# A change to a kernel

A Trainium2 kernel in Tile. Each change is traced through the code before it is run; then its result is given, and at the end why.

## The inputs

From the reference program:

~~~python
D_MODEL = 1024
BATCH = 1
SEQ = 512
DEPTH = 2
N_Q_HEADS = 8
N_KV_HEADS = 2
Q_PER_KV = N_Q_HEADS // N_KV_HEADS
HEAD_DIM = 64
WINDOW = 128
ATTN_BLOCK = 128
ATTN_Q_WIDTH = N_Q_HEADS * HEAD_DIM
ATTN_KV_WIDTH = N_KV_HEADS * HEAD_DIM
N_RET_HEADS = 8
RET_KEY_DIM = 32
RET_VAL_DIM = 64
RET_CHUNK = 128
RET_QK_WIDTH = N_RET_HEADS * RET_KEY_DIM
RET_V_WIDTH = N_RET_HEADS * RET_VAL_DIM
D_FF_DENSE = 2816
N_EXPERTS = 8
TOP_K = 2
D_FF_EXPERT = 1408
N_DENSE_LAYERS = (DEPTH + 1) // 2
N_MOE_LAYERS = DEPTH // 2
IN_SIZES = (ATTN_Q_WIDTH, ATTN_KV_WIDTH, ATTN_KV_WIDTH,
            RET_QK_WIDTH, RET_QK_WIDTH, RET_V_WIDTH, RET_V_WIDTH, RET_V_WIDTH,
            2 * D_MODEL)
IN_WIDTH = sum(IN_SIZES)
DEEPNORM_ALPHA = (2 * DEPTH) ** 0.25
DEEPNORM_BETA = (8 * DEPTH) ** -0.25
LN_EPS = 1e-5
GN_EPS = 1e-5
NEG_INF = -1e30
kernel_name = 'hybrid_swa_retention_moe_deepnorm'
~~~

The reference program's inputs, by name, type and shape:

~~~text
x: float32 [1, 512, 1024]
ln_emb_g: float32 [1024]
ln_emb_b: float32 [1024]
w_in: float32 [2, 1024, 4864]
b_gate: float32 [2, 2048]
sink_logits: float32 [2, 8]
decay_fwd: float32 [2, 8]
decay_bwd: float32 [2, 8]
w_o_attn: float32 [2, 512, 1024]
w_o_ret: float32 [2, 512, 1024]
w_out: float32 [2, 1024, 1024]
ln1_g: float32 [2, 1024]
ln1_b: float32 [2, 1024]
ffn_w1: float32 [1, 1024, 2816]
ffn_w3: float32 [1, 1024, 2816]
ffn_w2: float32 [1, 2816, 1024]
router_w: float32 [1, 1024, 8]
router_b: float32 [1, 8]
moe_w1: float32 [1, 8, 1024, 1408]
moe_w3: float32 [1, 8, 1024, 1408]
moe_w2: float32 [1, 8, 1408, 1024]
ln2_g: float32 [2, 1024]
ln2_b: float32 [2, 1024]
~~~

## The kernel

This version passes the check below. Parts that the changes do not touch are left out, as marked.

~~~python
import numpy as np
import concourse.bass as bass
import concourse.tile as tile
from concourse import mybir
F32 = mybir.dt.float32
F32R = mybir.dt.float32r
BF = mybir.dt.bfloat16
I32 = mybir.dt.int32
AF = mybir.ActivationFunctionType
OP = mybir.AluOpType
AX = mybir.AxisListType
S, D, DEPTH, T = 512, 1024, 2, 4
KT = D // 128
NE = 8
FE = 1408
NF = FE // 128
IN_ORDER = (0, 1, 2, 5, 6, 7, 8, 9, 10, 3, 4) + tuple(range(11, 19))
FSUB = ((0, 4), (4, 8), (8, 11))
MIX_CHUNKS = 27
FF_CHUNKS = NF + 6
ALPHA = (2 * DEPTH) ** 0.25
EPS = 1e-5
KSCALE = 32 ** -0.5
RAWS = 2
BIG = 1.0e30
POOL_COLS = 1024
ARMS = (0, 128, 256, 384, 448, 512)
def _kpm(w):
    k = w.shape[0] // 128
    return w.reshape(k, 128, w.shape[1]).transpose(1, 0, 2).reshape(128, -1)
def _head_perm():
    idx = []
    for i in range(4):
        idx += list(range(64 * i, 64 * i + 64)) + list(range(64 * (i + 4), 64 * (i + 4) + 64))
    return np.array(idx)
def _ff_chunks(w1, w3, w2):
    out = []
    for f in range(NF):
        c = slice(128 * f, 128 * f + 128)
        a = np.stack([w1[:, c], w3[:, c]], 1).reshape(D, 256)
        out.append(_kpm(a))
    for h in range(2):
        for a, b in FSUB:
            out.append(_kpm(w2[128 * a:128 * b, 512 * h:512 * h + 512]))
    return out
def _mix_chunks(w_in, w_oa, w_or, w_out):
    perm = _head_perm()
    w = np.concatenate([w_in[:, :512][:, perm], w_in[:, 512:]], 1)
    out = [_kpm(w[:, 256 * j:256 * j + 256]) for j in IN_ORDER]
    wo = np.concatenate([w_oa[perm], w_or], 0)
    out += [_kpm(wo[:, 256 * j:256 * j + 256]) for j in range(4)]
    for h in range(2):
        for kh in range(2):
            out.append(_kpm(w_out[512 * kh:512 * kh + 512, 512 * h:512 * h + 512]))
    return out
def chunk_widths():
    mix = [2048] * MIX_CHUNKS
    ff = [2048] * NF + [512 * (b - a) for _ in range(2) for a, b in FSUB]
    return mix + ff * 2 + mix + ff * NE
def pack(inp):
# ... lines 61 to 63 left out
    for h in range(2):
        c = slice(FE * h, FE * h + FE)
        parts += _ff_chunks(g['ffn_w1'][0][:, c], g['ffn_w3'][0][:, c], g['ffn_w2'][0][c])
    parts += _mix_chunks(g['w_in'][1], g['w_o_attn'][1], g['w_o_ret'][1], g['w_out'][1])
    for e in range(NE):
        parts += _ff_chunks(g['moe_w1'][0][e], g['moe_w3'][0][e], g['moe_w2'][0][e])
    wts = np.concatenate([p.ravel() for p in parts])
    lnv = np.stack([g['ln_emb_g'], g['ln_emb_b'],
                    g['ln1_g'][0], g['ln1_b'][0], g['ln2_g'][0], g['ln2_b'][0],
                    g['ln1_g'][1], g['ln1_b'][1], g['ln2_g'][1], g['ln2_b'][1]])
    bg = np.ascontiguousarray(g['b_gate'].reshape(DEPTH, 16, 128).transpose(2, 0, 1)).reshape(128, 32)
    rw = np.ascontiguousarray(_kpm(g['router_w'][0]))
    row = np.concatenate([g['sink_logits'].ravel(),
                          np.stack([g['decay_fwd'], g['decay_bwd']], 1).ravel(),
                          g['router_b'].ravel()])[None, :]
    return {'x': np.ascontiguousarray(g['x'][0]), 'wts': wts, 'lnv': lnv, 'bg': bg, 'rw': rw,
            'row': np.ascontiguousarray(row), 'cst': constants()}
CST = {}
def constants():
    p = np.arange(128)[:, None].astype(np.float64)
    cols, off = [], 0
    def add(name, a):
        nonlocal off
        a = np.asarray(a, np.float32)
        CST[name] = (off, a.shape[1])
        cols.append(a)
        off += a.shape[1]
    add('ident', np.eye(128))
    z = np.zeros((128, 30))
    z[:64, 14] = 1 / 64
    z[64:, 15] = 1 / 64
    add('zone', z)
    sel = np.zeros((128, 16))
    for r in range(16):
        sel[r, r] = 1
        sel[32 + r, r] = 1
    add('sel', sel)
    qs = np.zeros((128, 4))
    for i in range(4):
        qs[:64, i] = 2.0 ** (i + 1)
        qs[64:, i] = 2.0 ** (i + 5)
    add('qs', qs)
    add('misc', np.concatenate([np.full((128, 1), -0.5), np.full((128, 1), EPS), p, 127 - p], 1))
    add('sel4', p // 32 == np.arange(4)[None, :])
    add('iota8', np.tile(np.arange(8.0), (128, 4)))
    add('tri', (p < np.arange(128)[None, :]))
    add('tokid', np.concatenate([np.concatenate([p, p * 0 + 128.0 * t, p * 0 + 1], 1) for t in range(4)], 1))
    add('dump', 512 + p + 128 * np.arange(4)[None, :])
    q = np.arange(128)[:, None]
    kj = np.arange(384)[None, :]
    dist = np.abs(q - kj + 128)
    add('dist', np.where(dist <= 128, -8.0 * dist, -BIG))
    mm = np.arange(128)[None, :]
    add('dF', np.maximum(mm - p, 0))
    add('dB', np.maximum(p - mm, 0))
    add('mF', mm >= p)
    add('mB', p > mm)
    add('pos1', mm + 1 + 0 * p)
    add('posr', 128 - mm + 0 * p)
    add('bd', (p // 32) % 2 == mm // 64)
    add('iota', np.tile(np.arange(512.0) + 1, (128, 1)))
    return np.ascontiguousarray(np.concatenate(cols, 1))
constants()
CW = sum(n for _, n in CST.values())
PERSIST = ('ident', 'zone', 'sel', 'qs', 'misc', 'sel4', 'iota8', 'tri', 'tokid', 'dump')
PW = sum(CST[n][1] for n in PERSIST)
class Kern:
    def __init__(self, tc, args):
        self.tc, self.nc = tc, tc.nc
        self.x, self.wts, self.lnv, self.bg_d, self.rw_d, self.row_d, self.cst_d, self.out = args
        self.widths = chunk_widths()
        self.offs = np.concatenate([[0], np.cumsum([128 * w for w in self.widths])]).tolist()
        self.dma_next = 0
        self.depth = RAWS
        self.moe0 = 2 * MIX_CHUNKS + 2 * FF_CHUNKS
        self.side = []
        self.bank_i = 0
    def alloc(self, p, ps, dr):
        t = lambda n, s, d=F32: p.tile([128] + s, d, name=n)
# ... lines 143 to 151 left out
        self.mv = self.sm[:, 304:312].rearrange("p (t c) -> p t c", t=4)
        self.ve, self.rs = self.sm[:, 312:316], self.sm[:, 316:320]
        self.ps = [ps.tile([128, 512], F32, name=f'ps{i}') for i in range(8)]
        self.xd = dr.tile([S, D], F32, name='xd')
        self.pk = [dr.tile([256, S], F32, name=f'pk{j}') for j in range(4)]
        self.acc = [dr.tile([2 * S, 512], F32, name=f'acc{h}') for h in range(2)]
        a, r = self.A, self.RA
        self.VR = a[:, 0:2048].rearrange("p (t c) -> p t c", t=4)
        self.G = a[:, 2048:6144].rearrange("p (d i s) -> p d i s", d=2, i=4)
        self.GR = a[:, 0:4096].rearrange("p (m s) -> p m s", m=8)
        self.GA = a[:, 6144:10240].rearrange("p (m s) -> p m s", m=8)
        self.X = a[:, 6144:10240].rearrange("p (t c) -> p t c", t=4)
        self.TMP = a[:, 10240:17920]
        self.QP = r[:, 0:4096].rearrange("p (h s) -> p h s", h=8)
        self.KP = r[:, 4096:8192].rearrange("p (h s) -> p h s", h=8)
        self.ATH = r[:, 8192:10240].rearrange("p (i s) -> p i s", i=4)
        self.ATL = r[:, 10240:12288].rearrange("p (i s) -> p i s", i=4)
        self.QT = [r[:, 12288:12800], r[:, 12800:13312]]
        self.HH = r[:, 0:NF * 512].rearrange("p (f s) -> p f s", f=NF)
        self.HL = r[:, NF * 512:2 * NF * 512].rearrange("p (f s) -> p f s", f=NF)
# ... lines 172 to 186 left out
        self.RWP = r[:, 12288:13312].rearrange("p (k m) -> p k m", k=KT)
    def cs(self, name):
        o, n = CST[name]
        return self.cst[:, o:o + n]
    def load_const(self, dst, first, last):
        o = CST[first][0]
        n = CST[last][0] + CST[last][1] - o
        self.nc.sync.dma_start(dst[:, 0:n], self.cst_d[:, o:o + n])
    def raw_of(self, i):
        if i < self.moe0:
            return self.RAW[i % RAWS]
        return self.RAW2[(i - self.moe0) % len(self.RAW2)]
    def w_dma_to(self, n):
        while self.dma_next <= min(n, len(self.widths) - 1):
            i = self.dma_next
            w = self.widths[i]
            src = bass.AP(tensor=self.wts.tensor, offset=self.wts.offset + self.offs[i], ap=[[w, 128], [1, w]])
            if i == 0:
                for a in (0, 1024):
                    self.nc.sync.dma_start(self.raw_of(i)[:, a:a + 1024], src[:, a:a + 1024])
            else:
                self.nc.sync.dma_start(self.raw_of(i)[:, :w], src)
            self.dma_next += 1
    def w_split(self, i, pool=0):
# ... lines 211 to 215 left out
        for a in range(0, w, c):
            b = min(w, a + c)
            self.nc.scalar.copy(h[:, a:b], raw[:, a:b])
            m = max(a, min(b, w - pool))
            if m > a:
                self.nc.vector.tensor_sub(l[:, a:m], raw[:, a:m], h[:, a:m])
            if b > m:
                self.nc.gpsimd.tensor_sub(l[:, m:b], raw[:, m:b], h[:, m:b])
    def w_begin(self, i, pool=0):
        self.w_split(i + 1, pool)
        self.w_dma_to(i + 1 + self.depth)
    def w_view(self, i, k):
        w = self.widths[i]
        return (self.WH[i % 2][:, :w].rearrange("p (k c) -> p k c", k=k),
                self.WL[i % 2][:, :w].rearrange("p (k c) -> p k c", k=k))
    def mm3(self, out, ah, al, bh, bl, first, last):
        mm = self.nc.tensor.matmul
        mm(out, ah, bh, start=first, stop=False)
        mm(out, ah, bl, start=False, stop=False)
        mm(out, al, bh, start=False, stop=last)
    def bank(self, n):
        b = self.ps[self.bank_i % n]
        self.bank_i += 1
        return b
    def pump(self):
        while self.side:
            try:
                next(self.side[0])
                return
            except StopIteration:
                self.side.pop(0)
    def drain_side(self):
        while self.side:
            self.pump()
    def split_out(self, hi, lo, src):
        self.nc.scalar.copy(hi, src)
        self.nc.vector.tensor_sub(lo, src, hi)
    def ln_load(self, i, dst=None):
        dst = self.TMP if dst is None else dst
        self.ln_g, self.ln_b = dst[:, 0:1024], dst[:, 1024:2048]
        for j, o in ((2 * i, self.ln_g), (2 * i + 1, self.ln_b)):
            src = bass.AP(tensor=self.lnv.tensor, offset=self.lnv.offset + j * D, ap=[[0, 128], [1, D]])
            self.nc.sync.dma_start(o, src)
    def ln_stats(self, t, h):
        st = self.sm[:, 16 * t + 6 * h:16 * t + 6 * h + 6]
        self.nc.vector.bn_stats(st, self.X[:, t, 512 * h:512 * h + 512])
    def ln_prep(self, t, n=1):
        nc = self.nc
        for j in range(t, t + n):
            nc.vector.bn_aggr(self.mv[:, j, :], self.sm[:, 16 * j:16 * j + 12])
        nc.gpsimd.tensor_scalar(self.ve[:, t:t + n], self.mv[:, t:t + n, 1], EPS, None, op0=OP.add)
        nc.gpsimd.tensor_tensor(self.rs[:, t:t + n], self.ve[:, t:t + n], self.cs('misc')[:, 0:1].to_broadcast([128, n]), OP.pow)
    def ln_nm(self, t):
        self.nc.vector.scalar_tensor_tensor(self.ve[:, t:t + 1], self.mv[:, t, 0:1], -1.0, self.rs[:, t:t + 1],
                                            op0=OP.mult, op1=OP.mult)
    def ln_main(self, t, how='vv', w=512, nm_done=False):
        nc = self.nc
        mu, rs, nm = self.mv[:, t, 0:1], self.rs[:, t:t + 1], self.ve[:, t:t + 1]
        eng = {'v': nc.vector, 'p': nc.gpsimd}
        if how[0] == 'a' and not nm_done:
            self.ln_nm(t)
        for j, q in enumerate(range(0, D, w)):
            q = slice(q, q + w)
            x = self.X[:, t, q]
            if how[0] == 'a':
                nc.scalar.activation(x, x, AF.Identity, bias=nm, scale=rs)
                nc.vector.tensor_mul(x, x, self.ln_g[:, q])
                eng[how[1:][j % (len(how) - 1)]].tensor_add(x, x, self.ln_b[:, q])
            else:
                nc.vector.scalar_tensor_tensor(x, x, mu, self.ln_g[:, q], op0=OP.subtract, op1=OP.mult)
                nc.vector.scalar_tensor_tensor(x, x, rs, self.ln_b[:, q], op0=OP.mult, op1=OP.add)
    def x_transpose(self, t, banks):
        nc = self.nc
        ident = self.cs('ident')
        for h in range(2):
            b = banks[h]
            for k in range(4):
                nc.tensor.transpose(b[:, 128 * k:128 * k + 128], self.X[:, t, 512 * h + 128 * k:512 * h + 128 * k + 128], ident)
            self.split_out(self.XH[:, 4 * h:4 * h + 4, 128 * t:128 * t + 128],
                           self.XL[:, 4 * h:4 * h + 4, 128 * t:128 * t + 128], b.rearrange("p (k c) -> p k c", k=4))
    def x_spill(self, t):
        self.nc.sync.dma_start(self.xd[128 * t:128 * t + 128, :], self.X[:, t, :])
    def wst(self, i, m, b, tk=slice(0, S), mid=()):
        wh, wl = self.w_view(i, KT)
        c = slice(128 * m, 128 * m + 128)
        for k in range(KT):
            self.mm3(b[:, tk], wh[:, k, c], wl[:, k, c], self.XH[:, k, tk], self.XL[:, k, tk], k == 0, k == KT - 1)
            if k in mid:
                self.pump()
    def proj(self, i, nb, evac, mid=()):
        self.w_begin(i)
        for m in range(2):
            b = self.bank(nb)
            self.wst(i, m, b, mid=mid)
            evac(m, b)
            self.pump()
    def head(self, c0, ev0, ev1):
        bk = [self.ps[4 + j] for j in range(4)]
        lo, hi = slice(0, 256), slice(256, 512)
        for m in range(2):
            self.wst(c0, m, bk[m], lo)
        yield
        self.w_begin(c0)
        yield
        for m in range(2):
            self.wst(c0 + 1, m, bk[2 + m], lo)
        yield
        for n, ev in ((0, ev0), (1, ev1)):
            for m in range(2):
                self.wst(c0 + n, m, bk[2 * n + m], hi)
                if ev is ev0 or ev is ev1:
                    ev(m, bk[2 * n + m])
            if n == 0:
                self.w_begin(c0 + 1)
    def setup(self):
# ... lines 331 to 344 left out
        n = 2 * 8 + 2 * 2 * 8 + 8
        nc.sync.dma_start(self.rowt, bass.AP(tensor=self.row_d.tensor, offset=self.row_d.offset, ap=[[0, 128], [1, n]]))
        self.sink = self.rowt[:, 0:16]
        self.rb = self.rowt[:, 48:56]
# ... lines 349 to 352 left out
    def log_sigmoid(self):
# ... lines 354 to 356 left out
        ab, u, den, z, z2, acc = (w[:, j, :] for j in range(6))
        g = nc.gpsimd
        nc.scalar.activation(ab, d, AF.Abs)
        nc.scalar.activation(u, ab, AF.Exp, scale=-1.0)
# ... lines 361 to 376 left out
        g.tensor_tensor(t, self.lg.rearrange("p (a b) -> p a b", b=4),
                        self.cs('sel4')[:, None, :].to_broadcast([128, 8, 4]), OP.mult)
        g.tensor_add(t[:, :, 0:2], t[:, :, 0:2], t[:, :, 2:4])
        g.tensor_add(self.lgq[:, :, None], t[:, :, 0:1], t[:, :, 1:2])
    def emb(self, head):
        def trans(t, j):
            self.x_transpose(t, self.ps[2 * j:2 * j + 2])
            self.x_spill(t)
# ... lines 385 to 389 left out
        self.ln_nm(1)
        self.ln_main(0, 'avp', nm_done=True)
        self.ln_main(1, 'avp', nm_done=True)
        self.w_split(0, POOL_COLS)
        self.w_dma_to(RAWS)
# ... lines 395 to 402 left out
        self.ln_main(2, 'ap')
        self.ln_main(3, 'av')
        next(head)
        trans(2, 0)
        trans(3, 1)
        for _ in head:
            pass
        self.log_sigmoid()
    def attention(self, l):
        nc = self.nc
        tm = self.TMP
        P = [[tm[:, 1024 + 400 * (2 * s + g):1424 + 400 * (2 * s + g)] for g in range(2)] for s in range(3)]
        PT = [[tm[:, 3424 + 384 * (2 * s + g):3808 + 384 * (2 * s + g)] for g in range(2)] for s in range(2)]
        dist = tm[:, 4960:5344]
        ident = self.cs('ident')
        units = [(i, n) for i in range(4) for n in range(4)]
        sb, tb, obs = self.ps[3:5], self.ps[5:7], (self.ps[2], self.ps[7])
        vt = self.ps[5]
        for t in range(4):
            nc.tensor.transpose(vt[:, 128 * t:128 * t + 128], self.vat[:, 128 * t:128 * t + 128], ident)
        nc.vector.tensor_copy(self.VA.rearrange("p t c -> p (t c)"), vt)
        def keys(n):
            return max(n - 1, 0), min(n + 1, 3)
        def cols(u, g):
            o = 256 + 4 * (2 * (u % 2) + g)
            return (self.sm[:, o + j:o + j + 1] for j in range(4))
        def scores(u):
            i, n = units[u]
            j0, j1 = keys(n)
            w = 128 * (j1 - j0 + 1)
            c0 = 128 * (j0 - n + 1)
            qs, ks = slice(128 * n, 128 * n + 128), slice(128 * j0, 128 * j0 + w)
            for g in range(2):
                h = 4 * g + i
                r = slice(64 * g, 64 * g + 64)
                nc.tensor.matmul(sb[g][:, :w], self.QP[:, h, qs], self.KP[:, g, ks], start=True, stop=False)
                nc.tensor.matmul(sb[g][:, :w], self.QP[r, h, qs], self.KP[r, 2, ks], start=False, stop=True)
            for g in range(2):
                h = 4 * g + i
                p = P[u % 3][g]
                sk = self.sink[:, 8 * l + h:8 * l + h + 1]
                mx, ng, sm, ri = cols(u, g)
                nc.gpsimd.tensor_copy(p[:, 0:1], sk)
                nc.vector.tensor_tensor_reduce(p[:, 1:1 + w], sb[g][:, :w], dist[:, c0:c0 + w],
                                               0.125 * 2.0 ** -(h + 1), sk, OP.add, OP.max, mx)
                nc.vector.tensor_scalar(ng, mx, -1.0, None, op0=OP.mult)
                nc.scalar.activation(p[:, :1 + w], p[:, :1 + w], AF.Exp, bias=ng, accum_out=sm)
        def normalise(u):
            j0, j1 = keys(units[u][1])
            w = 128 * (j1 - j0 + 1)
            for g in range(2):
                mx, ng, sm, ri = cols(u, g)
                nc.vector.reciprocal(ri, sm)
            for g in range(2):
                mx, ng, sm, ri = cols(u, g)
                p = P[u % 3][g]
                nc.vector.tensor_scalar(p[:, 1:1 + w], p[:, 1:1 + w], ri, None, op0=OP.mult)
        def trans(u):
            i, n = units[u]
            j0, j1 = keys(n)
            w = 128 * (j1 - j0 + 1)
            for g in range(2):
                for j in range(j1 - j0 + 1):
                    nc.tensor.transpose(tb[g][:, 128 * j:128 * j + 128], P[u % 3][g][:, 1 + 128 * j:129 + 128 * j], ident)
            nc.scalar.copy(PT[u % 2][0][:, :w], tb[0][:, :w])
            nc.vector.tensor_copy(PT[u % 2][1][:, :w], tb[1][:, :w])
        def av(u):
            i, n = units[u]
            j0, j1 = keys(n)
            ob = obs[i % 2]
            for j in range(j0, j1 + 1):
                for g in range(2):
                    nc.tensor.matmul(ob[64 * g:64 * g + 64, 128 * n:128 * n + 128],
                                     self.VA[:, j, 64 * g:64 * g + 64],
                                     PT[u % 2][g][:, 128 * (j - j0):128 * (j - j0) + 128],
                                     start=(j == j0), stop=(j == j1))
            if n == 3:
                self.split_out(self.ATH[:, i, :], self.ATL[:, i, :], ob)
        U = len(units)
        for s in range(U + 3):
            if 1 <= s <= U:
                normalise(s - 1)
            if s >= 3:
                av(s - 3)
            if 2 <= s <= U + 1:
                trans(s - 2)
            if s < U:
                scores(s)
            yield
    def ret_tiles(self):
        tm = self.TMP
        self.r_cst = tm[:, 0:512].rearrange("p (a d s) -> p a d s", a=2, d=2)
        self.r_tab = tm[:, 512:2560].rearrange("p (h d s) -> p h d s", h=8, d=2)
        self.r_w = [tm[:, 2560 + 1024 * j:3584 + 1024 * j].rearrange("p (c d s) -> p c d s", c=4, d=2) for j in range(2)]
        self.r_k = tm[:, 2560:3584].rearrange("p (m s) -> p m s", m=2)
        self.r_qd = tm[:, 3584:4096].rearrange("p (m d s) -> p m d s", m=2, d=2)
        self.r_c2 = tm[:, 4096:4480]
        self.r_kd = tm[:, 4480:4496].rearrange("p (d h) -> p d h", d=2)
        self.r_gc = tm[:, 4496:4500].rearrange("p (d m) -> p d m", d=2)
        self.r_q = tm[:, 4608:6144].rearrange("p (m d c s) -> p m d c s", m=2, d=2, c=3)
        self.r_st = tm[:, 6144:7680].rearrange("p (d c m s) -> p d c m s", d=2, c=3, m=2)
        self.r_kt = self.A[:, 8192:9728].rearrange("p (d c f) -> p d c f", d=2, c=3)
    def ret_tables(self, l):
        nc = self.nc
        lgq = self.lgq.rearrange("p (l d m) -> p l d m", l=2, d=2)
        for d in range(2):
            pos = self.r_c2[:, 128 * d:128 * d + 128]
            for m in range(2):
                nc.scalar.activation(self.r_qd[:, m, d, :], pos, AF.Exp, scale=lgq[:, l, d, m:m + 1])
        for d in range(2):
            c = 16 * l + 8 * d
            nc.scalar.activation(self.r_kd[:, d, :], self.lg[:, c:c + 8], AF.Exp, scale=self.cs('misc')[:, 3 - d:4 - d])
        nc.scalar.activation(self.r_gc, lgq[:, l], AF.Exp, scale=128.0)
    def ev_qdec(self, m, b):
        for d in range(2):
            x = b[:, 128 - 128 * d:512 - 128 * d].rearrange("p (c s) -> p c s", c=3)
            self.nc.vector.tensor_tensor(self.r_q[:, m, d], x, self.r_qd[:, m, d, None, :].to_broadcast([128, 3, 128]), OP.mult)
    def retention(self, l):
        nc = self.nc
        tm = self.TMP
        sbk, yb, var = self.ps[3:5], self.ps[5:7], self.ps[7]
        zone, ident = self.cs('zone'), self.cs('ident')
        bd = self.r_c2[:, 256:384]
        def scores(h):
            for j in range(4):
                c = slice(128 * j, 128 * j + 128)
                nc.tensor.matmul(sbk[h % 2][:, c], self.KP[:, h, c], self.QP[:, h, c], start=True, stop=True)
            sv = sbk[h % 2].rearrange("p (c s) -> p c s", c=4)
            nc.vector.tensor_tensor(self.r_w[h % 2], sv[:, :, None, :].to_broadcast([128, 4, 2, 128]),
                                    self.r_tab[:, h, None].to_broadcast([128, 4, 2, 128]), OP.mult)
        def av(h):
            g = h % 2
            for j in range(4):
                w = self.r_w[g][:, j].rearrange("p d s -> p (d s)")
                nc.tensor.matmul(yb[j // 2][64 * g:64 * g + 64, 256 * (j % 2):256 * (j % 2) + 256],
                                 self.VR[:, j, 64 * h:64 * h + 64], w, start=j % 2 == 0, stop=False, skip_group_check=True)
        def cross(i):
            r = slice(64 * (i % 2), 64 * (i % 2) + 64)
            for d in range(2):
                for c in range(3):
                    j = c + 1 - d
                    o = 256 * (j % 2) + 128 * d
                    nc.tensor.matmul(yb[j // 2][:, o:o + 128], self.r_st[r, d, c, i // 2, :], self.r_q[r, i // 2, d, c, :],
                                     start=False, stop=True, skip_group_check=True)
        def silu(i):
            sq = tm[:, 512 * i:512 * i + 1024].rearrange("p (d s) -> p d s", d=2)
            for d, eng in ((0, nc.gpsimd), (1, nc.vector)):
                g = self.G[:, d, i, :]
                nc.scalar.activation(sq[:, d, :], g, AF.Sigmoid)
                eng.tensor_tensor(g, g, sq[:, d, :], OP.mult)
        def squares(i):
            sq = tm[:, 512 * i:512 * i + 1024].rearrange("p (d s) -> p d s", d=2)
            for hb in range(2):
                c = slice(256 * hb, 256 * hb + 256)
                y = yb[hb].rearrange("p (c d s) -> p d c s", c=2, d=2)
                nc.scalar.activation(sq[:, :, c].rearrange("p d (c s) -> p d c s", c=2), y, AF.Square)
                g = self.G[:, :, i, c].rearrange("p d (c s) -> p d c s", c=2)
                nc.vector.tensor_tensor(g, g, y, OP.mult)
        def variances(i):
            for d in range(2):
                q = 2 * i + d
                nc.tensor.matmul(var[0:16, :], zone[:, 14 - 2 * q:30 - 2 * q], tm[:, 512 * (i + d):512 * (i + d) + 512],
                                 start=(q == 0), stop=(q == 7))
        def k_trans(m):
            b = self.ps[7 - 2 * m]
            for j in range(4):
                nc.tensor.transpose(b[:, 128 * j:128 * j + 128], self.r_k[:, m, 128 * j:128 * j + 128], ident)
            bv = b.rearrange("p (c h e) -> p c h e", c=4, h=4)
            for d in range(2):
                nc.vector.tensor_tensor(
                    self.r_kt[:, d, :, 128 * m:128 * m + 128].rearrange("p c (h e) -> p c h e", h=4), bv[:, d:d + 3],
                    self.r_kd[:, d, None, 4 * m:4 * m + 4, None].to_broadcast([128, 3, 4, 32]), OP.mult)
        def kv(d, c, b):
            j = c + d
            for i in range(4):
                nc.tensor.matmul(b[64 * (i % 2):64 * (i % 2) + 64, 128 * (i // 2):128 * (i // 2) + 128],
                                 self.r_kt[:, d, c, 64 * i:64 * i + 64], self.VR[:, j, 128 * i:128 * i + 128],
                                 start=True, stop=True)
            nc.vector.tensor_tensor(self.r_st[:, d, c], b.rearrange("p (m s) -> p m s", m=2),
                                    bd[:, None, :].to_broadcast([128, 2, 128]), OP.mult)
        def state(d, c, c0):
            for m in range(2):
                nc.vector.scalar_tensor_tensor(self.r_st[:, d, c, m, :], self.r_st[:, d, c0, m, :], self.r_gc[:, d, m:m + 1],
                                               self.r_st[:, d, c, m, :], op0=OP.mult, op1=OP.add)
        for i in range(4):
            for h in (2 * i, 2 * i + 1):
                for d in range(2):
                    c = 16 * l + 8 * d + h
                    nc.scalar.activation(self.r_tab[:, h, d, :], self.r_cst[:, 0, d, :], AF.Exp, scale=self.lg[:, c:c + 1])
            t = self.r_tab[:, 2 * i:2 * i + 2]
            nc.gpsimd.tensor_tensor(t, t, self.r_cst[:, 1, None].to_broadcast([128, 2, 2, 128]), OP.mult)
            if i % 2:
                yield
        while not self.qk_ready:
            yield
        k_trans(0)
        yield
        k_trans(1)
        yield
        yield
        for c in range(3):
            kv(0, c, sbk[c % 2][:, 0:256])
            kv(1, 2 - c, yb[c % 2][:, 0:256])
            if c:
                state(0, c, c - 1)
                state(1, 2 - c, 3 - c)
            yield
        for s in range(9):
            if s >= 3 and s % 2:
                variances((s - 3) // 2)
            if s < 8:
                scores(s)
            if s >= 1:
                av(s - 1)
                if s % 2 == 0:
                    cross(s // 2 - 1)
                    squares(s // 2 - 1)
                else:
                    silu(s // 2)
            yield
        variances(3)
        v = nc.vector
        v16, vt, rt = tm[0:16, 2560:3072], tm[:, 3072:3136], tm[:, 3136:3200]
        rs = self.QT[0]
        nc.gpsimd.memset(rs[0:64, :].bitcast(F32), 0.0)
        nc.scalar.copy(v16, var[0:16, :])
        yield
        for t in range(4):
            nc.tensor.transpose(var[:, 16 * t:16 * t + 16], v16[:, 128 * t:128 * t + 128], ident[0:16, 0:16])
        v.tensor_scalar(vt, var[:, 0:64], EPS, None, op0=OP.add)
        nc.gpsimd.tensor_tensor(rt, vt, self.cs('misc')[:, 0:1].to_broadcast([128, 64]), OP.pow)
        for _ in range(8):
            yield
        for t in range(4):
            nc.tensor.transpose(var[0:16, 128 * t:128 * t + 128], rt[:, 16 * t:16 * t + 16], ident)
        v.tensor_copy(rs[0:16, :], var[0:16, :])
        v.tensor_sub(rs[32:48, :], var[0:16, :], rs[0:16, :])
        def selector(i):
            o = self.QT[1][0:64, 256 * (i % 2):256 * (i % 2) + 256].rearrange("p (c e) -> p c e", c=4)
            nc.gpsimd.tensor_copy(o, self.cs('sel')[0:64, 4 * i:4 * i + 4, None].to_broadcast([64, 4, 64]))
        selector(0)
        yield
        yield
        bk = [self.ps[5:7], self.ps[3:5]]
        for i in range(5):
            if i < 4:
                if i < 3:
                    selector(i + 1)
                for d in range(2):
                    c = 256 * (i % 2) + 128 * d
                    nc.tensor.matmul(bk[i % 2][d], self.QT[1][0:64, c:c + 128], rs[0:64, :], start=True, stop=True)
            if i >= 1:
                for d in range(2):
                    g = self.G[:, d, i - 1, :]
                    v.tensor_mul(g, g, bk[(i - 1) % 2][d])
                t = self.G[:, 0, i - 1, :]
                nc.gpsimd.tensor_add(t, t, self.G[:, 1, i - 1, :])
                nc.scalar.copy(self.QP[:, 2 * i - 2, :], t)
                nc.gpsimd.tensor_sub(self.KP[:, 2 * i - 2, :], t, self.QP[:, 2 * i - 2, :])
            yield
    def ev_q(self, j):
        nc = self.nc
        qs = self.cs('qs')
        def f(m, b):
            i = 2 * j + m
            for g in range(2):
                a = slice(64 * g, 64 * g + 64)
                z = slice(64 - 64 * g, 128 - 64 * g)
                h = 4 * g + i
                s = qs[a, i:i + 1]
                nc.scalar.activation(self.QP[a, h, :], b[a], AF.Copy, scale=s)
                nc.vector.scalar_tensor_tensor(self.QP[z, h, :], b[a], s, self.QP[a, h, :], op0=OP.mult, op1=OP.subtract)
        return f
    def mixer_head(self, base):
        return self.head(base, self.ev_q(0), self.ev_q(1))
    def mixer(self, l, base, nxt):
        nc = self.nc
        tm = self.TMP
        self.vat = tm[:, 0:512]
        self.VA = tm[:, 512:1024].rearrange("p (t c) -> p t c", t=4)
        self.load_const(tm[:, 4960:5344], 'dist', 'dist')
        cc = base + 2
        def ev_kv(m, b):
            if m == 0:
                for g in range(2):
                    a, z = slice(64 * g, 64 * g + 64), slice(64 - 64 * g, 128 - 64 * g)
                    nc.scalar.copy(self.KP[a, g, :], b[a])
                    nc.scalar.copy(self.KP[z, g, :], b[a])
                    nc.vector.tensor_sub(self.KP[a, 2, :], b[a], self.KP[a, g, :])
            else:
                nc.scalar.copy(self.vat, b)
        self.proj(cc, 3, ev_kv)
        cc += 1
        self.side = [self.attention(l)]
        for j in range(2):
            self.w_begin(cc)
            wh, wl = self.w_view(cc, KT)
            for t in range(4):
                b = self.bank(2)[:, 0:256]
                tk = slice(128 * t, 128 * t + 128)
                for k in range(KT):
                    self.mm3(b, self.XH[:, k, tk], self.XL[:, k, tk], wh[:, k, :], wl[:, k, :], k == 0, k == KT - 1)
                bv = b.rearrange("p (h e) -> p h e", h=4)
                mu = self.sm[:, 272 + 4 * t:276 + 4 * t]
                nc.vector.tensor_reduce(mu, bv, AX.X, OP.add)
                nc.vector.scalar_tensor_tensor(
                    self.VR[:, t, 256 * j:256 * j + 256].rearrange("p (h e) -> p h e", h=4),
                    mu[:, :, None].to_broadcast([128, 4, 64]), -1.0 / 64, bv, op0=OP.mult, op1=OP.add)
                self.pump()
            cc += 1
        for d in range(2):
            for j in range(2):
                def ev_g(m, b, d=d, j=j):
                    nc.vector.tensor_copy(self.G[:, d, 2 * j + m, :], b)
                self.proj(cc, 2, ev_g, mid=(3,))
                cc += 1
        self.drain_side()
        self.ret_tiles()
        self.load_const(self.r_c2, 'pos1', 'bd')
        self.load_const(tm[:, 0:512], 'dF', 'mB')
        self.ret_tables(l)
        self.qk_ready = False
        self.side = [self.retention(l)]
        def ev_qk(dst, rep, scale, pk):
            def f(m, b):
                if dst is self.QP:
                    self.ev_qdec(m, b)
                else:
                    nc.scalar.activation(self.r_k[:, m, :], b, AF.Copy, scale=scale)
                hi, lo = self.QT if m == 0 else (tm[:, 6144:6656].bitcast(F32R), tm[:, 6656:7168].bitcast(F32R))
                nc.scalar.activation(hi, b, AF.Copy, scale=scale)
                nc.vector.scalar_tensor_tensor(lo, b, scale, hi, op0=OP.mult, op1=OP.subtract)
# ... lines 735 to 739 left out
            return f
        self.proj(cc, 3, ev_qk(self.QP, (0, 0, 1, 1), 1.0, self.pk[0:2]))
        self.proj(cc + 1, 3, ev_qk(self.KP, (0, 1, 0, 1), KSCALE, self.pk[2:4]))
        cc += 2
        self.qk_ready = True
        self.pump()
        def ev_gate(dst, gi, j):
            def f(m, b):
                q = 2 * j + m
                c = 16 * l + 8 * gi + q
                nc.scalar.activation(dst[:, q, :], b, AF.Sigmoid, bias=self.bg[:, c:c + 1])
            return f
# ... lines 752 to 759 left out
        for j in range(4):
            self.w_begin(cc)
            wh, wl = self.w_view(cc, KT)
            for m in range(2):
                q = 2 * j + m
                c = slice(128 * m, 128 * m + 128)
                ba, br = self.bank(8), self.bank(8)
                for k in range(4):
                    self.mm3(ba, wh[:, k, c], wl[:, k, c], self.ATH[:, k, :], self.ATL[:, k, :], k == 0, k == 3)
                for k in range(4):
                    self.mm3(br, wh[:, 4 + k, c], wl[:, 4 + k, c], self.QP[:, 2 * k, :], self.KP[:, 2 * k, :], k == 0, k == 3)
                t1 = tm[:, 2048 + 1024 * (q % 2):2560 + 1024 * (q % 2)]
                t2 = tm[:, 2560 + 1024 * (q % 2):3072 + 1024 * (q % 2)]
                nc.vector.tensor_mul(t1, self.GA[:, q, :], ba)
                nc.vector.tensor_mul(t2, self.GR[:, q, :], br)
                nc.gpsimd.tensor_add(t1, t1, t2)
                self.split_out(self.XH[:, q, :], self.XL[:, q, :], t1)
            cc += 1
        for t in range(T):
            nc.sync.dma_start(self.X[:, t, :], self.xd[128 * t:128 * t + 128, :])
        def wo_mm(ch, t, b, kh):
            wh, wl = self.w_view(ch, 4)
            tk = slice(128 * t, 128 * t + 128)
            for k in range(4):
                kk = 4 * kh + k
                self.mm3(b, self.XH[:, kk, tk], self.XL[:, kk, tk], wh[:, k, :], wl[:, k, :],
                         kh == 0 and k == 0, kh == 1 and k == 3)
        self.tok_out([(cc, cc + 1), (cc + 2, cc + 3)], wo_mm, True, nxt, spill=l == 1, last=l == 1)
        assert cc + 4 == base + MIX_CHUNKS
    def tok_out(self, groups, mmf, first, nxt=None, spill=False, last=False):
        nc = self.nc
        def add(t, h, b):
            x = self.X[:, t, 512 * h:512 * h + 512]
            if first:
                nc.vector.scalar_tensor_tensor(x, x, ALPHA, b, op0=OP.mult, op1=OP.add)
            else:
                nc.vector.tensor_add(x, x, b)
            if nxt:
                self.ln_stats(t, h)
        def trans(t, j):
            self.x_transpose(t, self.ps[2 * j:2 * j + 2])
            if spill:
                self.x_spill(t)
        for h, chunks in enumerate(groups):
            bk = self.ps[4 * h:4 * h + 4]
            split = nxt and h == 1
            lead = chunks[:-2] if split else chunks
            for n, ch in enumerate(lead):
                self.w_begin(ch)
                for t in range(T):
                    mmf(ch, t, bk[t], n)
                    if n == len(chunks) - 1:
                        add(t, h, bk[t])
            if not split:
                continue
            n, a, b = len(lead), chunks[-2], chunks[-1]
            self.w_begin(a)
            mmf(a, 0, bk[0], n)
            mmf(b, 0, bk[0], n + 1)
            add(0, 1, bk[0])
            self.ln_prep(0)
            self.ln_main(0)
            mmf(a, 1, bk[1], n)
            mmf(b, 1, bk[1], n + 1)
            trans(0, 0)
            add(1, 1, bk[1])
            self.ln_prep(1)
            self.ln_main(1)
            mmf(a, 2, bk[2], n)
            mmf(a, 3, bk[3], n)
            trans(1, 1)
            self.w_begin(b)
            if last:
                self.w_dma_to(self.moe0 + 4)
            mmf(b, 2, bk[2], n + 1)
            add(2, 1, bk[2])
            self.ln_prep(2)
            mmf(b, 3, bk[3], n + 1)
            next(nxt)
            add(3, 1, bk[3])
            next(nxt)
            self.ln_prep(3)
# ... lines 842 to 850 left out
    def ev_ff(self, f, n=S):
        nc = self.nc
        st = {}
        def ev(m, b):
            if m == 0:
                g = st['g'] = self.FT[f % len(self.FT)][:, :n]
                nc.scalar.activation(g, b[:, :n], AF.Silu)
            else:
                g = st['g']
                nc.vector.tensor_mul(g, g, b[:, :n])
                self.split_out(self.HH[:, f, :n], self.HL[:, f, :n], g)
        return ev
    def zero_dump(self):
        z = self.TMP[:, 4928:5440]
        self.nc.gpsimd.memset(z, 0.0)
        for h in range(2):
            dv = self.acc[h][S:2 * S, :].rearrange("(r p) c -> p r c", p=128)
            self.nc.gpsimd.dma_start(dv, z[:, None, :].to_broadcast([128, 4, 512]))
    def ff_head(self, base):
        self.FT = [self.TMP[:, 2048 + 512 * j:2560 + 512 * j] for j in range(4)]
        return self.head(base, self.ev_ff(0), self.ev_ff(1))
    def ffn(self, base, nxt):
        cc = base
        self.ln_load(2)
        for hh in range(2):
            for f in range(2 if hh == 0 else 0, NF):
                self.proj(cc + f, 8, self.ev_ff(f))
            if hh == 0:
                self.zero_dump()
            cc += NF
            def mmf(ch, t, b, n):
                a, z = FSUB[n]
                wh, wl = self.w_view(ch, z - a)
                tk = slice(128 * t, 128 * t + 128)
                for f in range(a, z):
                    self.mm3(b, self.HH[:, f, tk], self.HL[:, f, tk], wh[:, f - a, :], wl[:, f - a, :],
                             f == 0, f == NF - 1)
            self.tok_out([(cc, cc + 1, cc + 2), (cc + 3, cc + 4, cc + 5)], mmf, hh == 0,
                         nxt if hh else None, spill=hh == 1)
            cc += 6
    def moe_consts(self):
        nc = self.nc
        rw = self.rw.rearrange("p (k e) -> p k e", k=KT)
        nc.vector.memset(self.RWP.rearrange("p k m -> p (k m)").bitcast(F32), 0.0)
        self.split_out(self.RWP[:, :, 0:8], self.RWP[:, :, 8:16], rw)
        nc.gpsimd.memset(self.ONE, 1.0)
        nc.gpsimd.tensor_copy(self.TRI, self.cs('tri'))
        for e in range(NE):
            nc.gpsimd.tensor_copy(self.TID[:, e, :, 0:3], self.cs('tokid').rearrange("p (t c) -> p t c", t=4))
        self.load_const(self.iota, 'iota', 'iota')
# ... lines 901 to 915 left out
            nc.tensor.transpose(self.lgt[:, 16 * t:16 * t + 16], lt[:, 128 * t:128 * t + 128], self.cs('ident')[0:16, 0:16])
    def routing(self):
# ... lines 918 to 936 left out
        AB = self.AB
# ... lines 938 to 972 left out
    def one_hots(self, e, eng):
        for t in range(4):
            eng.tensor_scalar(self.OHS[:, t, :], self.iota, self.rkm[:, t, e:e + 1], None, op0=OP.is_equal)
    def list_mm(self, e, b, c0, c1):
        for c in range(4):
            for t in range(4):
                self.nc.tensor.matmul(b[:, 6 * c + c0:6 * c + c1], self.OHS[:, t, 128 * c:128 * c + 128],
                                      self.TID[:, e, t, c0:c1], start=t == 0, stop=t == 3)
# ... lines 981 to 994 left out
    def list_gate(self, e, b):
        bv = b[:, 0:24].rearrange("p (c w) -> p c w", c=4)
        o = 4 * (e % 2)
        self.nc.vector.tensor_reduce(self.GS[:, o:o + 4], bv[:, :, 3:6], AX.X, OP.add)
    def gather(self, e, c):
        o = 4 * (e % 2) + c
        self.nc.gpsimd.indirect_dma_start(
            out=self.XG[:, c, :], out_offset=None, in_=self.xd[:, :],
            in_offset=bass.IndirectOffsetOnAxis(ap=self.LST[:, o:o + 1], axis=0))
    def gathers(self, e):
        nc, tc = self.nc, self.tc
        pool = mybir.EngineType.Pool
        val = nc.values_load(self.CAT[0:1, e:e + 1], engines=(pool,), min_val=0, max_val=len(ARMS) - 1)
        for k in tc.Switch({pool: val}, len(ARMS)):
            for c in range(1, -(-ARMS[k] // 128)):
                self.gather(e, c)
    def xg_transpose(self, c, banks):
        nc = self.nc
        ident = self.cs('ident')
        for h in range(2):
            b = banks[h]
            for k in range(4):
                o = 512 * h + 128 * k
                nc.tensor.transpose(b[:, 128 * k:128 * k + 128], self.XG[:, c, o:o + 128], ident)
            self.split_out(self.XH[:, 4 * h:4 * h + 4, 128 * c:128 * c + 128],
                           self.XL[:, 4 * h:4 * h + 4, 128 * c:128 * c + 128], b.rearrange("p (k c) -> p k c", k=4))
# ... lines 1021 to 1033 left out
    def next_list(self, e, b):
        if e + 1 < NE:
            self.list_mm(e + 1, b, 0, 6)
            self.list_tok(e + 1, b)
            self.list_gate(e + 1, b)
            self.gather(e + 1, 0)
            self.gathers(e + 1)
# ... lines 1041 to 1121 left out
    def g_transpose(self, a, z):
        nc = self.nc
        j = a // 4
        b = self.ps[3 + j % 2]
        for i in range(z - a):
            nc.tensor.transpose(b[:, 128 * i:128 * i + 128], self.GT[j % 2][:, 128 * i:128 * i + 128], self.cs('ident'))
        bv = b[:, :128 * (z - a)].rearrange("p (i s) -> p i s", i=z - a)
        self.split_out(self.HH[:, a:z, 0:128], self.HL[:, a:z, 0:128], bv)
    def stage1_weights(self, e, cc, n):
        self.bank_i = 0
        self.FT = self.GT
        for f in range(NF):
            self.w_begin(cc + f)
            ev = self.ev_ff(f, n)
            for m in range(2):
                b = self.bank(6)
                self.wst(cc + f, m, b, slice(0, n))
                ev(m, b)
            if f == 3:
                self.next_list(e, self.ps[7])
    def acc_init(self, t0, eng):
        nc = self.nc
        for t in (t0, t0 + 1):
            x = self.X[:, t, :]
            eng.mul(x, x, ALPHA)
            for h in range(2):
                nc.sync.dma_start(self.acc[h][128 * t:128 * t + 128, :], x[:, 512 * h:512 * h + 512])
    def moe(self):
        nc, tc = self.nc, self.tc
        self.depth = len(self.RAW2)
        self.w_dma_to(self.moe0 + self.depth)
        self.acc_init(2, nc.scalar)
        self.routing()
        self.xg_transpose(0, self.ps[0:2])
        self.gathers(0)
        vals = [nc.values_load(self.CAT[0:1, e:e + 1], min_val=0, max_val=len(ARMS) - 1) for e in range(NE)]
        for e in range(NE):
            for k in tc.Switch(vals[e], len(ARMS)):
                self.arm(e, ARMS[k])
    def final_load(self, h):
        for t in range(T):
            self.nc.sync.dma_start(self.XG[:, t, 512 * h:512 * h + 512], self.acc[h][128 * t:128 * t + 128, :])
    def final_stats(self, h):
        for t in range(T):
            self.ln_stats(t, h)
    def final_out(self, add=None):
        nc, v, g = self.nc, self.nc.vector, self.nc.gpsimd
        mv, rs, nm = self.mv, self.rs, self.ve
        a, z = slice(0, 704), slice(704, D)
        def right(t):
            x = self.X[:, t, z]
            nc.scalar.activation(x, x, AF.Identity, bias=nm[:, t:t + 1], scale=rs[:, t:t + 1])
            g.tensor_mul(x, x, self.ln_g[:, z])
            g.tensor_add(x, x, self.ln_b[:, z])
            if t == T - 1:
                nc.scalar.dma_start(self.out[128 * t:128 * t + 128, z], x)
        def left(t):
            x, mu, r = self.X[:, t, a], mv[:, t, 0:1], rs[:, t:t + 1]
            v.scalar_tensor_tensor(x, x, mu, self.ln_g[:, a], op0=OP.subtract, op1=OP.mult)
            v.scalar_tensor_tensor(x, x, r, self.ln_b[:, a], op0=OP.mult, op1=OP.add)
            if t == T - 1:
                nc.sync.dma_start(self.out[128 * t:128 * t + 128, a], x)
            else:
                nc.sync.dma_start(self.out[128 * t:128 * t + 128, :], self.X[:, t, :])
# ... lines 1186 to 1202 left out
    def place_slots(self, nch):
        for c in range(nch):
            self.nc.gpsimd.tensor_scalar(self.XH[:, c, :], self.iota, self.sm[:, 296 + c:297 + c], None, op0=OP.is_equal)
# ... lines 1206 to 1220 left out
        def add(t):
            x = self.X[:, t, 512:1024]
            nc.vector.tensor_add(x, x, bt[t])
        self.final_out(add)
    def body(self):
        self.setup()
        b1 = MIX_CHUNKS
        b2 = b1 + 2 * FF_CHUNKS
        self.emb(self.mixer_head(0))
        self.mixer(0, 0, self.ff_head(b1))
        self.ffn(b1, self.mixer_head(b2))
        self.mixer(1, b2, self.router_wrap())
        self.moe()
    def router_wrap(self):
        r = self.router_head()
        yield from r
def build(tc, args):
    with tc.tile_pool(name='sb', bufs=1) as p, \
            tc.tile_pool(name='ps', bufs=1, space=bass.MemoryType.PSUM) as ps, \
            tc.tile_pool(name='dr', bufs=1, space=bass.MemoryType.DRAM) as dr, \
            tc.manual_schedule():
        k = Kern(tc, args)
        k.alloc(p, ps, dr)
        k.body()
_NAMES = ('x', 'wts', 'lnv', 'bg', 'rw', 'row', 'cst')
def kernel(**inputs):
# ... lines 1247 to 1251 left out
    for name in _NAMES:
        a = packed[name]
        arrays[f"in_{name}_dram"] = a
        args.append(nc.dram_tensor(f"in_{name}_dram", a.shape, mybir.dt.from_np(a.dtype), kind="ExternalInput").ap())
    out = nc.dram_tensor("out_0_dram", (S, D), F32, kind="ExternalOutput").ap()
# ... lines 1257 to 1261 left out
~~~

## The check

Each version is built for the chip and then run in the instruction-level simulator with its race detector on. The run must end, and the outputs must be finite and agree with the reference within bounds. A version can fail by a data race, a semaphore race, a deadlock, NaN or inf, wrong values, a read of memory that it has not written, or a refusal by the build. The simulator fills memory that was never written with NaN and refuses most reads of bytes that still belong to an earlier tile. Tile gives a tile its slot at its first write; tiles of one tag take their slots in the order in which the code first writes them, while other ready work may be reordered; a deadlock over slots is found when the kernel is built. The race detector takes semaphore waits and drains, with what follows from them, as order. Queue order serves between TensorE's matmuls and transposes, except in the row-tile case below; on another engine it does not order a compute instruction's write after an earlier compute instruction's read, whatever the distance. It also counts as data races, when nothing orders them, two engines on one PSUM bank and 32-partition quadrant, reads included; two matmuls from different row tiles of one tiling mode into one bank and quadrant; and two Pool instructions in which different Q7 cores both read or both write the same 16 partitions, the cores being counted from each operand's start partition. A wait on an engine's compute instruction covers its earlier compute instructions. Most reads of SBUF or PSUM bytes last written under another tensor's name are refused, padding included.

## Change 1, to the kernel above

~~~diff
--- before.py
+++ after.py
@@ -95,8 +95,9 @@
     add('zone', z)
     sel = np.zeros((128, 16))
     for r in range(16):
-        sel[r, r] = 1
-        sel[32 + r, r] = 1
+        i, d, half = r // 4, r // 2 % 2, r % 2
+        sel[8 * d + 2 * i + half, r] = 1
+        sel[32 + 8 * d + 2 * i + half, r] = 1
     add('sel', sel)
     qs = np.zeros((128, 4))
     for i in range(4):
@@ -434,9 +435,8 @@
             qs, ks = slice(128 * n, 128 * n + 128), slice(128 * j0, 128 * j0 + w)
             for g in range(2):
                 h = 4 * g + i
-                r = slice(64 * g, 64 * g + 64)
                 nc.tensor.matmul(sb[g][:, :w], self.QP[:, h, qs], self.KP[:, g, ks], start=True, stop=False)
-                nc.tensor.matmul(sb[g][:, :w], self.QP[r, h, qs], self.KP[r, 2, ks], start=False, stop=True)
+                nc.tensor.matmul(sb[g][:, :w], self.QP[:, h, qs], self.KP[:, 2 + g, ks], start=False, stop=True)
             for g in range(2):
                 h = 4 * g + i
                 p = P[u % 3][g]
@@ -530,12 +530,13 @@
             sv = sbk[h % 2].rearrange("p (c s) -> p c s", c=4)
             nc.vector.tensor_tensor(self.r_w[h % 2], sv[:, :, None, :].to_broadcast([128, 4, 2, 128]),
                                     self.r_tab[:, h, None].to_broadcast([128, 4, 2, 128]), OP.mult)
-        def av(h):
-            g = h % 2
+        def av(i):
             for j in range(4):
-                w = self.r_w[g][:, j].rearrange("p d s -> p (d s)")
-                nc.tensor.matmul(yb[j // 2][64 * g:64 * g + 64, 256 * (j % 2):256 * (j % 2) + 256],
-                                 self.VR[:, j, 64 * h:64 * h + 64], w, start=j % 2 == 0, stop=False, skip_group_check=True)
+                for g in range(2):
+                    h = 2 * i + g
+                    w = self.r_w[g][:, j].rearrange("p d s -> p (d s)")
+                    nc.tensor.matmul(yb[j // 2][64 * g:64 * g + 64, 256 * (j % 2):256 * (j % 2) + 256],
+                                     self.VR[:, j, 64 * h:64 * h + 64], w, start=j % 2 == 0, stop=False, skip_group_check=True)
         def cross(i):
             r = slice(64 * (i % 2), 64 * (i % 2) + 64)
             for d in range(2):
@@ -560,9 +561,8 @@
                 nc.vector.tensor_tensor(g, g, y, OP.mult)
         def variances(i):
             for d in range(2):
-                q = 2 * i + d
-                nc.tensor.matmul(var[0:16, :], zone[:, 14 - 2 * q:30 - 2 * q], tm[:, 512 * (i + d):512 * (i + d) + 512],
-                                 start=(q == 0), stop=(q == 7))
+                nc.tensor.matmul(var[32 * d:32 * d + 8, :], zone[:, 14 - 2 * i:22 - 2 * i], tm[:, 512 * (i + d):512 * (i + d) + 512],
+                                 start=(i == 0), stop=(i == 3))
         def k_trans(m):
             b = self.ps[7 - 2 * m]
             for j in range(4):
@@ -607,29 +607,34 @@
                 state(0, c, c - 1)
                 state(1, 2 - c, 3 - c)
             yield
-        for s in range(9):
-            if s >= 3 and s % 2:
-                variances((s - 3) // 2)
-            if s < 8:
-                scores(s)
-            if s >= 1:
-                av(s - 1)
-                if s % 2 == 0:
-                    cross(s // 2 - 1)
-                    squares(s // 2 - 1)
-                else:
-                    silu(s // 2)
+        for i in range(4):
+            scores(2 * i)
+            scores(2 * i + 1)
+            if i:
+                variances(i - 1)
+            silu(i)
             yield
+            av(i)
+            cross(i)
+            squares(i)
+            yield
+        yield
         variances(3)
         v = nc.vector
-        v16, vt, rt = tm[0:16, 2560:3072], tm[:, 3072:3136], tm[:, 3136:3200]
+        v16, vt, rt = tm[:, 2560:3072], tm[:, 3072:3136], tm[:, 3136:3200]
         rs = self.QT[0]
-        nc.gpsimd.memset(rs[0:64, :].bitcast(F32), 0.0)
-        nc.scalar.copy(v16, var[0:16, :])
+        vb = (var, sbk[0])
+        nc.gpsimd.memset(rs.bitcast(F32), 0.0)
+        for d in range(2):
+            r = slice(32 * d, 32 * d + 8)
+            nc.scalar.copy(v16[r, :], var[r, :])
         yield
-        for t in range(4):
-            nc.tensor.transpose(var[:, 16 * t:16 * t + 16], v16[:, 128 * t:128 * t + 128], ident[0:16, 0:16])
-        v.tensor_scalar(vt, var[:, 0:64], EPS, None, op0=OP.add)
+        for d in range(2):
+            r = slice(32 * d, 32 * d + 8)
+            for t in range(4):
+                nc.tensor.transpose(vb[d][:, 8 * t:8 * t + 8], v16[r, 128 * t:128 * t + 128], ident[r, r])
+            v.tensor_scalar(vt.rearrange("p (t c) -> p t c", t=4)[:, :, 8 * d:8 * d + 8],
+                            vb[d][:, 0:32].rearrange("p (t c) -> p t c", t=4), EPS, None, op0=OP.add)
         nc.gpsimd.tensor_tensor(rt, vt, self.cs('misc')[:, 0:1].to_broadcast([128, 64]), OP.pow)
         for _ in range(8):
             yield
@@ -638,8 +643,8 @@
         v.tensor_copy(rs[0:16, :], var[0:16, :])
         v.tensor_sub(rs[32:48, :], var[0:16, :], rs[0:16, :])
         def selector(i):
-            o = self.QT[1][0:64, 256 * (i % 2):256 * (i % 2) + 256].rearrange("p (c e) -> p c e", c=4)
-            nc.gpsimd.tensor_copy(o, self.cs('sel')[0:64, 4 * i:4 * i + 4, None].to_broadcast([64, 4, 64]))
+            o = self.QT[1][:, 256 * (i % 2):256 * (i % 2) + 256].rearrange("p (c e) -> p c e", c=4)
+            nc.gpsimd.tensor_copy(o, self.cs('sel')[:, 4 * i:4 * i + 4, None].to_broadcast([128, 4, 64]))
         selector(0)
         yield
         yield
@@ -650,7 +655,7 @@
                     selector(i + 1)
                 for d in range(2):
                     c = 256 * (i % 2) + 128 * d
-                    nc.tensor.matmul(bk[i % 2][d], self.QT[1][0:64, c:c + 128], rs[0:64, :], start=True, stop=True)
+                    nc.tensor.matmul(bk[i % 2][d], self.QT[1][:, c:c + 128], rs, start=True, stop=True)
             if i >= 1:
                 for d in range(2):
                     g = self.G[:, d, i - 1, :]
@@ -688,7 +693,8 @@
                     a, z = slice(64 * g, 64 * g + 64), slice(64 - 64 * g, 128 - 64 * g)
                     nc.scalar.copy(self.KP[a, g, :], b[a])
                     nc.scalar.copy(self.KP[z, g, :], b[a])
-                    nc.vector.tensor_sub(self.KP[a, 2, :], b[a], self.KP[a, g, :])
+                    nc.vector.tensor_sub(self.KP[a, 2 + g, :], b[a], self.KP[a, g, :])
+                    nc.vector.tensor_sub(self.KP[z, 2 + g, :], b[a], self.KP[a, g, :])
             else:
                 nc.scalar.copy(self.vat, b)
         self.proj(cc, 3, ev_kv)
~~~

### Trace

1. The hunks, in order.
 - `constants`: the 1s of `sel` move to rows `8d+2i+half` and `32+8d+2i+half`; shape stays [128,16].
 - attention `scores`: the second matmul into `sb[g]` (ps3, ps4) has K=128 and reads `KP[:, 2+g]`.
 - retention `av(i)`: handles both heads of a pair, j outside, g inside, into `yb` (ps5, ps6).
 - `variances(i)`: writes `var[32d:32d+8]` (ps7) with 8 columns of `zone`.
 - main loop: four pairs with two yields each, then one yield.
 - statistics: `v16` on two partition blocks, transposes into `vb = (var, sbk[0])`, `vt` filled in two parts, memset of all of `rs`.
 - `selector` and the last matmuls: K goes from 64 to 128.
 - `ev_kv`: the low part of K goes to `KP[a, 2+g]` and `KP[z, 2+g]`.

2. `sel` and the row numbering. `zone` has 1/64 at column 14 (partitions 0-63) and column 15 (64-127). For i=0 the slice 14:22 puts these at local columns 0 and 1; for i=1, 12:20 puts them at 2 and 3; for i=3, 8:16 puts them at 6 and 7. So pair i, half s, direction d lands in `var` row 32d+2i+s.
 The transposes put it in column 8t+2i+s of `vb[d]`, and `vt` takes it at 16t+8d+2i+s. The second transposes, of `rt[:, 16t:16t+16]`, put it in row 8d+2i+s of `var`, then of `rs`.
 `selector(i)` takes columns 4i..4i+3, where r=4i+2d+s has its 1 at 8d+2i+s and, for the low part, at 32 plus that. Example r=7: i=1, d=1, s=1, row 11; statistic row 8+2+1=11. The numberings agree, and no other printed line reads `sel`.

3. Attention operands. `ev_q` puts the high part of q in `QP[a,h]` and the low part in `QP[z,h]`. `ev_kv` puts k high in both halves of `KP[:,g]`. The first matmul gives (qh+ql)·kh. The second now gives qh·kl on half a plus ql·kl on half z; the extra term is the exact product's missing part and tiny.
 Are all 128 partitions of `KP[:, 2]` and `KP[:, 3]` written? For g=0, a=0-63 and z=64-127 in slot 2; for g=1, a=64-127 and z=0-63 in slot 3. Both complete, through views of `r`, the same buffer as `QP` and `HH`, so no foreign name arises. Slot 3 is columns 5632-6143, inside `KP` and outside `ATH` at 8192.
 The new subtraction shifts partitions between inputs (a) and output (z). `ev_q` already has VectorE write `QP[z]` from `b[a]` and `QP[a]`. The Trainium skill's page on VectorE warns of two SBUF inputs that start in different quadrants; here one input is PSUM and one SBUF, so this is not that case.

4. `av(i)`. i=0: j=0 g=0 starts on `yb[0][0:64, 0:256]`, j=0 g=1 starts on `yb[0][64:128, 0:256]`, then j=1 writes columns 256:512 of each without start. Does the second start clear the first group's bits? By the Trainium skill's PSUM page a start clears one bank on the 32-partition quadrants written; 0-63 and 64-127 are disjoint. For j=1 the bits of 256:512 are clear, hence an overwrite. j=2, 3 repeat this on `yb[1]`. Both use K=128, so no two row tiles meet.
 `cross(i)` adds afterwards with K=64 at row 64(i%2). The next pair's other row tile comes only after `squares(i)` has read the bank and `av(i+1)` has been held for that read.

5. `r_w` and the scratch. `scores(2i)` and `scores(2i+1)` fill `r_w[0]` and `r_w[1]`, and `av(i)` reads both before `scores(2i+2)` replaces slot 0.
 Does `silu(i)` destroy an `r_tab` still wanted? It writes tm[512i:512i+1024]; `r_tab[h]` is at 512+256h. i=0 covers heads 0 and 1, whose scores were just issued; i=1 reaches column 1535, heads 0-3, with scores 2 and 3 issued; i=3 covers 1536:2560, heads 4-7, all issued. `r_cst` is last read before the loop.
 Does `silu(i)` destroy squares not yet summed? `variances(i-1)` reads 512(i-1) up to 512(i-1)+1024 and is written before `silu(i)`. The reuse is in the right order, and the dependency tracking gives the waits.

6. Yield count. Old: s=0..8 gives 9. New: 4·2+1=9. `variances(3)` follows the ninth in both. The last `av` and `cross` move from the ninth segment to the eighth, so reads of `VR` and `r_st` end earlier. The gate lines that could overwrite `VR` through `GR` are partly left out, but no read moved later against them.

7. `var` groups. d=0 starts on quadrant 0, then d=1 on quadrant 1 of ps7, both open until i=3. Could the simulator object to two open groups in one bank? The clears are per quadrant. Attention's own `av` holds two groups open in one `ob`, on partitions 0-63 and 64-127, with the same `start=(j == j0)` form and no `skip_group_check`, and that version passes. K=128 for both, so these are column tiles at 0 and 32, legal starts.

8. Statistics. ScalarE copies rows 0-7 and 32-39 into `v16`; the transposes read only those rows, with `ident[0:8,0:8]` and `ident[32:40,32:40]`, both true identities on the operand's partitions.
 These are two row tiles, at 0 and 32. Is there a shared bank? d=0 writes ps7, d=1 writes ps3. The last users of ps3 are `scores(6)` and its VectorE read, tracked; the next writer is `bk[1][0]`, after the `vt` read. Nothing shares a bank between the two tiles.
 `vb[d][:, 0:32]` is fully written, 4 times 8 columns on 128 partitions. The two VectorE writes cover 16t+0..7 and 16t+8..15, all 64 columns that the `pow` reads. Each takes one PSUM input.
 `v16` overlays `r_w[0]`, whose last reader `av(3)` is two segments earlier and tracked.

9. Final matmuls. `rs` is zeroed on 128 partitions, then rows 0-15 and 32-47 are written. `QT[1]` gets 128 partitions from `sel`, zero beyond row 47. No NaN can enter the added K rows. Pool operands all start at partition 0, so each Q7 core keeps its own 16 partitions. Products per output stay high plus low of one statistic.

10. Weighing. No fault was found. The riskiest new access is the pair of transposes from row tiles 0 and 32, closed by `vb = (var, sbk[0])`, which gives them separate banks. Next is the pair of open groups in `var`, closed by the disjoint quadrants. The forecast is that the version passes, with a small remainder for a race or a builder check on the new shapes.

Verdict before the run: it passes the check (chance of passing: 88 in 100).

### Result

The version passed the check. It also gave the right result on a Trainium2 chip.

## Why change 1 passed

A near version failed with a data race:

~~~text
PsumBankConflict: PSUM bank conflict (core 0): PE WRITE(ps7_84) and the earlier PE WRITE(ps7_84) both use PSUM bank 7, partitions 0-31, and nothing orders them: the earlier instruction is PE instruction #1241 and engine PE is only synchronized with PE instructions through #1228. PSUM collision: two Tensor Engine matmuls from different row tiles (stationary operands at SBUF partitions 0 and 32, tiling mode 32x128) write the same PSUM bank quadrant (partitions 0-127 and 0-127) without ordering. The PE array runs different row tiles of one tiling mode concurrently; on trn2 this is NRT error 1004 (PSUM_COLLISION) at 4 or more fp32 columns per matmul and silently wrong sums at 1-2 columns.
[cut]
~~~

From that version to this one:

~~~diff
--- before.py
+++ after.py
@@ -624,4 +624,5 @@
         v16, vt, rt = tm[:, 2560:3072], tm[:, 3072:3136], tm[:, 3136:3200]
         rs = self.QT[0]
+        vb = (var, sbk[0])
         nc.gpsimd.memset(rs.bitcast(F32), 0.0)
         for d in range(2):
@@ -632,6 +633,7 @@
             r = slice(32 * d, 32 * d + 8)
             for t in range(4):
-                nc.tensor.transpose(var[:, 16 * t + 8 * d:16 * t + 8 * d + 8], v16[r, 128 * t:128 * t + 128], ident[r, r])
-        v.tensor_scalar(vt, var[:, 0:64], EPS, None, op0=OP.add)
+                nc.tensor.transpose(vb[d][:, 8 * t:8 * t + 8], v16[r, 128 * t:128 * t + 128], ident[r, r])
+            v.tensor_scalar(vt.rearrange("p (t c) -> p t c", t=4)[:, :, 8 * d:8 * d + 8],
+                            vb[d][:, 0:32].rearrange("p (t c) -> p t c", t=4), EPS, None, op0=OP.add)
         nc.gpsimd.tensor_tensor(rt, vt, self.cs('misc')[:, 0:1].to_broadcast([128, 64]), OP.pow)
         for _ in range(8):
~~~

The place most easily broken is the pair of transpose groups over `v16[r, ...]`. With `r = slice(32 * d, 32 * d + 8)` their operands start at SBUF partitions 0 and 32, so they are two row tiles of one tiling mode. Each output spans 128 partitions, hence every quadrant of whatever bank it is given.

The line that keeps it right is `vb = (var, sbk[0])`: d=0 writes ps7 and d=1 writes ps3. `v.tensor_scalar` then collects each bank into its own eight columns of every sixteen in `vt`.

The near version sent both groups to `var[:, 16 * t + 8 * d:16 * t + 8 * d + 8]`. The columns were disjoint, the bank was not. Its message names two PE writes to ps7, "stationary operands at SBUF partitions 0 and 32, tiling mode 32x128", with nothing ordering them. The rule is in the message and in the Trainium skill's PSUM page: different row tiles may not write one bank at the same time, and software must order them. Queue order does not serve there.

The fixed version passed the simulator and gave the right result on a chip.

The trace in hindsight. The forecast was right. Step 8 decided it: it found the row tiles at 0 and 32 and asked whether they share a bank, and step 10 ranked that risk first, closed by `vb = (var, sbk[0])`. The numbering in step 2, the coverage of `KP` slots 2 and 3 in step 3 and the nine yields in step 6 recount correctly. The pass settles for the checker the doubt of step 7 over two open groups in `var`. Step 6 touched left-out gate lines without resting on them. Step 5 left the waits to dependency tracking, which the run bears out.

To carry over. When a change makes transposes or matmuls of one tiling mode take operands from different 32-partition row starts, check that the row tiles write different PSUM banks or quadrants, or that a wait or drain orders them; disjoint columns of one bank and quadrant do not separate them.
